# A change to a kernel

A Trainium2 kernel in Tile for eight cores. Each change is traced through the code before it is run; then its result is given, and at the end why.

## The inputs

From the reference program:

~~~python
D_MODEL = 1024
BATCH = 1
SEQ = 1024
DEPTH = 2
GROUP_WIDTH = D_MODEL // 2
D_MIX = 3 * GROUP_WIDTH
BLOCK = 128
RMS_EPS = 1e-6
NEG_INF = -1e30
MLA_HEADS = 8
MLA_NOPE_DIM = 64
MLA_ROPE_DIM = 32
MLA_QK_DIM = MLA_NOPE_DIM + MLA_ROPE_DIM
MLA_V_DIM = 64
MLA_Q_LORA = 256
MLA_KV_LORA = 128
ROPE_THETA = 10000.0
CONV_DIM = GROUP_WIDTH
CONV_WIDTH = 3
SWA_HEADS = 8
SWA_KV_HEADS = 2
SWA_GROUP = SWA_HEADS // SWA_KV_HEADS
SWA_HEAD_DIM = 64
SWA_WINDOW = 128
IN_SPLITS = (
    MLA_Q_LORA, MLA_KV_LORA, MLA_ROPE_DIM, GROUP_WIDTH,
    CONV_DIM, CONV_DIM, CONV_DIM, GROUP_WIDTH,
    SWA_HEADS * SWA_HEAD_DIM, SWA_KV_HEADS * SWA_HEAD_DIM,
    SWA_KV_HEADS * SWA_HEAD_DIM, GROUP_WIDTH,
)
IN_COLS = sum(IN_SPLITS)
kernel_name = "hymba_mla_shortconv_swa_hybrid"
_drawn_inputs = setup_float32
def setup_float32(seed: int = 0) -> dict:
    key = jax.random.key(0)
    ks = jax.random.split(key, 14)
    f32 = jnp.float32
    def nrm(k, shape, scale):
        return jax.random.normal(k, shape, f32) * scale
    def gain(k, n):
        return 1.0 + 0.02 * jax.random.normal(k, (DEPTH, n), f32)
    return {
        "x": jax.random.normal(ks[0], (BATCH, SEQ, D_MODEL), f32),
        "norm_g": gain(ks[1], D_MODEL),
        "w_in": nrm(ks[2], (DEPTH, D_MODEL, IN_COLS), D_MODEL ** -0.5),
        "mla_q_a_norm": gain(ks[3], MLA_Q_LORA),
        "mla_w_qb": nrm(ks[4], (DEPTH, MLA_Q_LORA, MLA_HEADS * MLA_QK_DIM), MLA_Q_LORA ** -0.5),
        "mla_kv_a_norm": gain(ks[5], MLA_KV_LORA),
        "mla_w_kvb": nrm(ks[6], (DEPTH, MLA_KV_LORA, MLA_HEADS * (MLA_NOPE_DIM + MLA_V_DIM)), MLA_KV_LORA ** -0.5),
        "mla_q_norm": gain(ks[7], MLA_QK_DIM),
        "mla_k_norm": gain(ks[8], MLA_QK_DIM),
        "conv_w": nrm(ks[9], (DEPTH, CONV_WIDTH, CONV_DIM), CONV_WIDTH ** -0.5),
        "swa_q_norm": gain(ks[10], SWA_HEAD_DIM),
        "swa_k_norm": gain(ks[11], SWA_HEAD_DIM),
        "swa_sinks": nrm(ks[12], (DEPTH, SWA_HEADS), 0.5),
        "w_out": nrm(ks[13], (DEPTH, D_MIX, D_MODEL), D_MIX ** -0.5),
    }
def setup_float32(seed=0):
    import zlib
    import numpy as np
    out = dict(_drawn_inputs(seed))
    spreads = {}
    factors = {'norm_g': 2.693,
     'mla_q_a_norm': 8.0,
     'mla_kv_a_norm': 8.0,
     'mla_q_norm': 8.0,
     'mla_k_norm': 8.0,
     'swa_q_norm': 8.0,
     'swa_k_norm': 8.0,
     'swa_sinks': 200.0}
    for name, (base, spread) in spreads.items():
        noise = np.random.default_rng([zlib.crc32(name.encode()), seed]).standard_normal(out[name].shape)
        drawn = base * np.exp(spread * noise) if base else spread * noise
        out[name] = __import__('jax').numpy.asarray(drawn.astype(out[name].dtype))
    for name, factor in factors.items():
        out[name] = (out[name] * factor).astype(out[name].dtype)
    return out
def setup_inputs():
    return {k: jnp.asarray(v).astype(jnp.bfloat16) for k, v in setup_float32(0).items()}
~~~

## The kernel

This version passes the check below. Parts that the changes do not touch are left out, as marked.

~~~python
import numpy as np
import ml_dtypes
import concourse.bass as bass
import concourse.tile as tile
from concourse import mybir
from concourse.libnrt import PhysicalAddress, get_dma_mask_from_physical, logical_to_physical_core_id
from concourse.kernels.custom_comms.operand import DstId, remote_transfer
A = mybir.AluOpType
F = mybir.ActivationFunctionType
BF = mybir.dt.bfloat16
H = mybir.dt.float16
F32 = mybir.dt.float32
X = mybir.AxisListType.X
# ... lines 14 to 20 left out
def _tables():
# ... lines 22 to 26 left out
    blk = np.zeros((128, 128), np.float32)
# ... lines 28 to 34 left out
    bias = np.zeros((4, 128, 4, 256), np.float32)
# ... lines 36 to 45 left out
    flag = np.repeat((np.arange(8) >= 2).astype(np.float32), 128)[:, None]
    t["rope"] = np.concatenate([co, co, -si, si, flag], axis=1).astype(np.float32)
    return t
class K:
    pass
def kernel(tc, ins, outs):
# ... lines 52 to 61 left out
    with ExitStack() as es:
        cp = es.enter_context(tc.sbuf_pool(name="const", bufs=1))
        wp = es.enter_context(tc.sbuf_pool(name="w", bufs=1))
        ap_ = es.enter_context(tc.sbuf_pool(name="act", bufs=1))
        sp = es.enter_context(tc.sbuf_pool(name="small", bufs=2))
        pp = es.enter_context(tc.psum_pool(name="ps", bufs=1))
        nc.scalar.preload_act_table_set("natural_log_exp_and_others")
        def psF(shape, dt=F32):
            return pp.tile(shape, dt, name="psF", tag="F", bufs=8)
        x_bf = ap_.tile([128, 1024], BF, name="x_bf")
# ... lines 72 to 77 stand in the diff
        ident16 = cp.tile([128, 128], H, name="ident16")
        nc.vector.tensor_copy(out=ident16[:], in_=ident)
        epst = cp.tile([128, 1], F32, name="epst")
        nc.vector.memset(epst[:], EPS)
        onec = cp.tile([128, 1], BF, name="onec")
        nc.vector.memset(onec[:], 1.0)
        rope = cp.tile([128, 65], F32, name="rope")
        flag = rope[:, 64:65]
        bias = [cp.tile([128, 4, 256], BF, name=f"bias{b}") for b in range(2)]
        W = [K(), K()]
        prev_dma = []
        def wload(out, in_, eng=None):
            d = (eng or nc.sync).dma_start(out=out, in_=in_)
            if len(prev_dma) >= 4:
                tc.add_manual_dep(d.ins, prev_dma[-4].ins.name,
# ... lines 93 to 96 left out
        def load_weights(l, part):
# ... lines 98 to 107 left out
            elif part == 1:
                w.sq = wp.tile([128, 8, 256], BF, name=f"wsq{l}", tag="wsq")
                w.skv = wp.tile([128, 8, 2, 64], BF, name=f"wskv{l}", tag="wskv")
                w.sg = wp.tile([128, 8, 256], BF, name=f"wsg{l}", tag="wsg")
                w.c = wp.tile([128, 8, 4, 256], BF, name=f"wc{l}", tag="wc")
                w.gm = wp.tile([128, 8, 512], BF, name=f"wgm{l}", tag="wgm", bufs=1)
# ... lines 114 to 132 left out
                    ld_gm()
            else:
                w.o = wp.tile([128, 8, 1024], BF, name=f"wo{l}", tag="wo", bufs=2)
                wo = w_out[l].rearrange("(c p) n -> p c n", p=128)
                wod = w_out[l].rearrange("(c q p) n -> p c q n", p=128, q=2)
                for i in range(2):
                    for q in range(2):
# ... lines 140 to 157 stand in the diff
            e.dma_start(out=S_.gc[:, :, 1], in_=ins["mla_k_norm"][:, 0:64].rearrange("l p -> p l"))
            for h in range(2):
                e.dma_start(out=S_.gs[64 * h:64 * h + 64, :, 0], in_=ins["swa_q_norm"].rearrange("l p -> p l"))
                e.dma_start(out=S_.gs[64 * h:64 * h + 64, :, 1], in_=ins["swa_k_norm"].rearrange("l p -> p l"))
            e.dma_start(out=S_.sink[:], in_=ins["swa_sinks"][:, bass.ds(par * 4, 4)].unsqueeze(0)
                        .to_broadcast([128, 2, 4]))
            for l in range(2):
# ... lines 165 to 170 stand in the diff
            cc, ss_ = rope[:, 0:32], rope[:, 32:64]
            gqf = cp.tile([128, 2, 32], F32, name="gqf")
            g.tensor_scalar(out=gqf[:], in0=S_.gq[:], scalar1=sc, scalar2=None, op0=A.mult)
            T4 = cp.tile([128, 2, 4, 32], F32, name="T4")
            for l in range(2):
                for i, src in ((0, gqf), (2, S_.gk)):
# ... lines 177 to 185 stand in the diff
            g.tensor_scalar(out=gcf[:], in0=S_.gc[:, :, 0], scalar1=sc, scalar2=None, op0=A.mult)
            g.tensor_tensor(out=gcol[0:64, :], in0=gcf[:], in1=S_.gc[:, :, 1], op=A.mult)
            gsw = cp.tile([128, 2], F32, name="gsw_")
            g.tensor_scalar(out=gsw[:], in0=S_.gs[:, :, 0], scalar1=0.125, scalar2=None, op0=A.mult)
            gsw2 = cp.tile([128, 2], F32, name="gsw2")
            g.tensor_tensor(out=gsw2[:], in0=gsw[:], in1=S_.gs[:, :, 1], op=A.mult)
            nsink = cp.tile([128, 2, 4], F32, name="nsink")
            for l in range(2):
                g.tensor_scalar(out=nsink[:, l, :].rearrange("p (h m) -> p h m", h=2),
                                in0=S_.sink[:, l, :].rearrange("p (m h) -> p h m", h=2), scalar1=-1.0, scalar2=None,
                                op0=A.mult)
            cwf = cp.tile([128, 2, 2, 3], F32, name="cwf")
            g.tensor_copy(out=cwf[:], in_=S_.cw[:])
# ... lines 199 to 205 stand in the diff
                w.cwf = cwf[:, l]
        def prep_diag(l):
            w = W[l]
            w.dg = cp.tile([128, 2, 3, 128], H, name=f"dg{l}", tag="dg")
            for m in range(2):
                for j in range(3):
                    nc.vector.tensor_scalar(out=w.dg[:, m, j, :], in0=ident16[:], scalar1=w.cwf[:, m, j:j + 1],
                                            scalar2=None, op0=A.mult)
# ... lines 214 to 227 left out
        def rsqrt(out_, in_, scale, bias_ap):
            t = sp.tile(list(in_.shape), F32, name="rs_t", tag=f"rs{in_.shape[-1]}")
            nc.scalar.activation(out=t[:], in_=in_, func=F.Ln, bias=bias_ap, scale=scale)
            nc.scalar.activation(out=out_, in_=t[:], func=F.Exp, scale=-0.5)
        def arms():
            for arm in tc.SwitchCoreId([POOL], n=512):
                me = arm.logical % 8
# ... lines 235 to 239 left out
        def low8(mask):
            bits = [b for b in range(16) if mask >> b & 1]
            assert len(bits) >= 8
            return sum(1 << b for b in bits[:8])
        def pair_send(name, dst, dst_slot, src_of):
            with tc.collective(replica_groups=GROUPS, shared_outs=[dst[:]], sems=1, stream="pair",
                               alternate_barrier_sems=True) as cc:
                for me, target, arm in arms():
                    tr = []
                    for d in range(2):
                        pa, mask = target((me & ~1) | d)
                        mask &= 0x00FF if d == (me & 1) else 0xFF00
                        assert mask.bit_count() == 8
                        tr.append(remote_transfer(dst_ids=[DstId(rid=pa.rid, pnc=pa.pnc)], dma_engine_mask=mask,
# ... lines 254 to 268 stand in the diff
                n = cc.remote_dma_broadcast_einops(dst[:], src[:], remote_sem=cc.sems[0], **pat)
                cc.wait_inc(cc.sems[0], n, acquire=[dst[:]])
        def gate(ps, shape, name):
            xc = ap_.tile(shape, H, name="gxc", tag="gxc", bufs=2)
            nc.vector.tensor_scalar(out=xc[:], in0=ps, scalar1=-40.0, scalar2=None, op0=A.max)
            t = ap_.tile(shape, F32, name="gt", tag="gt", bufs=1)
            nc.scalar.activation(out=t[:], in_=xc[:], func=F.Exp, scale=-1.0)
            nc.scalar.activation(out=t[:], in_=t[:], func=F.Ln, bias=1.0)
            s = ap_.tile(shape, H, name="gs16", tag="gs16", bufs=1)
            nc.scalar.activation(out=s[:], in_=t[:], func=F.Exp, scale=-1.0)
# ... lines 279 to 281 left out
        qkv_s = ap_.tile([128, 8, 258], H, name="qkv_s")
        nc.vector.memset(qkv_s[:, :, 256:258], 1.0)
        kTm = ap_.tile([128, 1024], H, name="kTm")
        nc.vector.memset(kTm[96:97, :], 1.0)
        tpar = nc.tensor.partition_id() % 2
        E_ = mybir.EngineType
        es.enter_context(tc.manual_schedule(engines={E_.PE, E_.Activation, E_.DVE, E_.Pool}))
        def gate_a(ps, shape):
            xc = ap_.tile(shape, H, name="gxc", tag="gxc", bufs=2)
            nc.vector.tensor_scalar(out=xc[:], in0=ps, scalar1=-40.0, scalar2=None, op0=A.max)
            return xc
        def gate_b(xc, shape):
            t = ap_.tile(shape, F32, name="gt", tag="gt", bufs=1)
            nc.scalar.activation(out=t[:], in_=xc[:], func=F.Exp, scale=-1.0)
            nc.scalar.activation(out=t[:], in_=t[:], func=F.Ln, bias=1.0)
            s = ap_.tile(shape, H, name="gs16", tag="gs16", bufs=1)
            nc.scalar.activation(out=s[:], in_=t[:], func=F.Exp, scale=-1.0)
            return s
        def gate_c(xc, s, shape, name):
            g = ap_.tile(shape, H, name=name, tag=name)
            nc.vector.tensor_tensor(out=g[:], in0=xc[:], in1=s[:], op=A.mult)
            return g
        warm = cp.tile([128, 512], H, name="warm")
        nc.vector.memset(warm[:], 0.0)
        def heat(n):
            pw = psF([128, 512])
# ... lines 308 to 313 stand in the diff
            ss = sp.tile([128, 2], F32, name="ss")
            xg_ = ap_.tile([128, 1024], H, name="xg_", tag="xg_")
            for n in range(2):
                sl = slice(n * 512, (n + 1) * 512)
                junk = ap_.tile([128, 512], BF, name="junk", tag="junk")
                nc.scalar.activation(out=junk[:], in_=x_cur[n], func=F.Square, accum_out=ss[:, n:n + 1])
                nc.vector.tensor_tensor(out=xg_[:, sl], in0=x_cur[n], in1=gx[:, l, sl], op=A.mult)
            sst = sp.tile([128, 1], F32, name="sst")
            nc.vector.tensor_tensor(out=sst[:], in0=ss[:, 0:1], in1=ss[:, 1:2], op=A.add)
            r = sp.tile([128, 1], F32, name="r")
# ... lines 324 to 327 left out
            for n in range(2):
                pt = psF([128, 4, 128])
                for k in range(4):
                    nc.tensor.matmul(pt[:, k, :], lhsT=xg_[:, (4 * n + k) * 128:(4 * n + k + 1) * 128], rhs=dr[:],
                                     start=True, stop=True)
                if n == 0:
                    nc.vector.tensor_copy(out=hown[:, 0:4], in_=pt[:])
                else:
                    nc.scalar.copy(out=hown[:, 4:8], in_=pt[:])
            h2 = ap_.tile([128, 2, 8, 128], H, name="h2", tag="h2")
# ... lines 338 to 343 stand in the diff
                for k in range(8):
                    nc.tensor.matmul(pl[:, m, :], lhsT=w.lat[:, k, m * 128:(m + 1) * 128], rhs=hown[:, k, :],
                                     start=(k == 0), stop=(k == 7))
            for m in (2, 0, 1):
                pl_mm(m)
            for k in range(8):
                nc.tensor.matmul(pm[:, 0:32], lhsT=hown[:, k, :], rhs=w.lat[:, k, 384:416],
                                 start=(k == 0), stop=(k == 7))
            lsq = ap_.tile([128, 3, 128], BF, name="lsq", tag="lsq")
            nc.scalar.activation(out=lsq[:], in_=pl[:], func=F.Square)
# ... lines 354 to 357 left out
            pg = None
            if l == 1:
                pg = psF([128, 512])
# ... lines 361 to 368 left out
            pkvs = [psF([128, 4, 128]) for n in range(2)]
# ... lines 370 to 384 left out
            nc.vector.tensor_scalar(out=eq[:], in0=mkr[:, 32:33], scalar1=EPS / 256, scalar2=EPS * EPS, op0=A.mult,
                                    op1=A.add)
            rkv = sp.tile([128, 1], F32, name="rkv")
            rsqrt(rkv[:], mkr[:, 33:34], 1.0 / 128, epst[:])
            kr2 = sp.tile([128, 32], F32, name="kr2")
            skr = sp.tile([128, 1], F32, name="skr")
            nc.scalar.activation(out=kr2[:], in_=mkr[:, 0:32], func=F.Square, accum_out=skr[:])
            sqk = ap_.tile([128, 8, 64], F32, name="sqk", tag="sqk")
            for n in range(2):
                nc.scalar.activation(out=sqk[:, 4 * n:4 * n + 4], in_=pkvs[n][:, :, 0:64], func=F.Square, scale=rkv[:])
# ... lines 395 to 400 stand in the diff
            nc.vector.tensor_tensor(out=ku[:, 0:16], in0=mkr[:, 16:32], in1=w.k2[:, 0:16], op=A.mult)
            nc.vector.tensor_tensor(out=ku[:, 16:32], in0=mkr[:, 0:16], in1=w.k2[:, 16:32], op=A.mult)
            nc.vector.tensor_tensor(out=kt[:], in0=kt[:], in1=ku[:], op=A.add)
            ek = sp.tile([128, 1], F32, name="ek")
            nc.vector.tensor_scalar(out=ek[:], in0=skr[:], scalar1=1.0 / 96, scalar2=EPS, op0=A.mult, op1=A.add)
            q1 = ap_.tile([128, 8, 32], F32, name="q1", tag="q1")
            q2 = ap_.tile([128, 8, 32], F32, name="q2", tag="q2")
            st = sp.tile([128, 16], F32, name="st")
            def qrope(n):
                hs = slice(4 * n, 4 * n + 4)
                nc.vector.tensor_tensor(out=q1[:, hs], in0=pqs[n][:, :, 64:96],
                                        in1=w.t1.unsqueeze(1).to_broadcast([128, 4, 32]), op=A.mult)
                nc.vector.tensor_tensor(out=q2[:, hs, 0:16], in0=pqs[n][:, :, 80:96],
                                        in1=w.t2[:, 0:16].unsqueeze(1).to_broadcast([128, 4, 16]), op=A.mult)
                nc.vector.tensor_tensor(out=q2[:, hs, 16:32], in0=pqs[n][:, :, 64:80],
                                        in1=w.t2[:, 16:32].unsqueeze(1).to_broadcast([128, 4, 16]), op=A.mult)
            qrope(0)
            nc.vector.tensor_reduce(out=st[:, 8:16], in_=sqk[:], axis=X, op=A.add)
            rk = sp.tile([128, 8], F32, name="rk")
            rsqrt(rk[:], st[:, 8:16], 1.0 / 96, ek[:])
            qrope(1)
# ... lines 422 to 430 stand in the diff
                hs = slice(4 * n, 4 * n + 4)
                nc.vector.tensor_tensor(out=qkv_s[:, hs, 96:160], in0=pkvs[n][:, :, 0:64],
                                        in1=rkk[:, hs].unsqueeze(2).to_broadcast([128, 4, 64]), op=A.mult)
            nc.vector.tensor_tensor(out=qkv_s[:, :, 160:192], in0=kt[:].unsqueeze(1).to_broadcast([128, 8, 32]),
                                    in1=rk[:].unsqueeze(2).to_broadcast([128, 8, 32]), op=A.mult)
            nc.vector.tensor_tensor(out=q1[:], in0=q1[:], in1=q2[:], op=A.add)
            for n in range(2):
                hs = slice(4 * n, 4 * n + 4)
                nc.vector.tensor_tensor(out=qkv_s[:, hs, 0:64], in0=pqs[n][:, :, 0:64],
                                        in1=rq[:, hs].unsqueeze(2).to_broadcast([128, 4, 64]), op=A.mult)
            nc.vector.tensor_tensor(out=qkv_s[:, :, 64:96], in0=q1[:],
# ... lines 442 to 447 stand in the diff
                                 rhs=h2[:, :, k, :], start=(k == 0), stop=(k == 7))
            ssk = ap_.tile([64, 256], BF, name="ssk", tag="ssk")
            nc.scalar.activation(out=ssk[:], in_=pk[0:64, 0:256], func=F.Square)
            pv = psF([128, 2, 64])
            for b in range(2):
                for k in range(8):
                    nc.tensor.matmul(pv[:, b, :], lhsT=h2[:, b, k, :], rhs=w.skv[:, k, 1, :], start=(k == 0),
                                     stop=(k == 7))
            nc.tensor.matmul(pk[0:64, 256:512], lhsT=blk[0:64, 0:64], rhs=ssk[:], start=True, stop=True)
            ha = ap_.tile([128, 196], H, name="ha", tag="ha")
            vS = ap_.tile([128, 3, 64], H, name="vS", tag="vS")
            nc.scalar.copy(out=vS[:, 1:3, :], in_=pv[:])
# ... lines 460 to 486 stand in the diff
            nc.vector.tensor_copy(out=ha[:, 192:196].rearrange("p (a b) -> p a b", a=2), in_=U[:, :, 256:258])
# ... lines 488 to 515 stand in the diff
                two = t >= 2
                nm = sp.tile([128, 2], H, name="nm", bufs=4)
                nm2 = sp.tile([128, 2, 2], F32, name="nm2") if two else None
                nms_[t] = nm
                for i in range(2):
                    qb = 2 * t + i
                    d0 = qb * 128
                    for kh in range(1 + two):
                        a = kh * 512
                        n = min(d0 + 128, a + 512) - a
                        ps = psF([128, 512])
# ... lines 527 to 534 left out
                        dst = nm2[:, kh, i:i + 1] if two else nm[:, i:i + 1]
# ... lines 536 to 545 left out
            def sexp(t):
                for jp in range(t + 1):
                    ps = psF([128, 512])
# ... lines 549 to 568 left out
            def pv_mm(t):
                po = psF([128, 2, 66])
                for i in range(2):
                    qb = 2 * t + i
                    for j in range(qb + 1):
                        c0 = 256 if j == 2 * t + 1 else (j % 2) * 256 + i * 128
                        nc.tensor.matmul(po[:, i, :], lhsT=pTs[t, j // 2][:, c0:c0 + 128], rhs=qkv[:, j, 192:258],
                                         start=(j == 0), stop=(j == qb))
                rl = sp.tile([128, 2, 1], F32, name="rl")
                nc.vector.reciprocal(out=rl[:], in_=po[:, :, 64:65])
                nc.vector.tensor_tensor(out=o_s[:, 2 * t:2 * t + 2, :], in0=po[:, :, 0:64],
# ... lines 580 to 586 stand in the diff
            sexp(3)
            smax(1)
            proj_mm(psg, w.sg, (1,))
# ... lines 590 to 739 stand in the diff
                        for me, target, arm in arms():
                            pa, mask = target(0)
                            cc.remote_dma_fused([remote_transfer(
                                dst_ids=[DstId(rid=pa.rid, pnc=pa.pnc)], dma_engine_mask=mask,
                                remote_sem=cc.sems[0].sem, src=x_new[:, sl], dst=xg[:, me, n, :])])
                            if me == 0:
                                tot = 0
# ... lines 747 to 749 left out
                                cc.wait_inc(cc.sems[0], tot, acquire=[xg[:, :, n, :]])
# ... lines 751 to 754 left out
~~~

## The check

Each version is built for the chip and then run in the instruction-level simulator with its race detector on. The run must end, and the outputs must be finite and agree with the reference within bounds. A version can fail by a data race, a semaphore race, a deadlock, NaN or inf, wrong values, a read of memory that it has not written, or a refusal by the build. The simulator fills memory that was never written with NaN and refuses most reads of bytes that still belong to an earlier tile. Tile gives a tile its slot at its first write; tiles of one tag take their slots in the order in which the code first writes them, while other ready work may be reordered; a deadlock over slots is found when the kernel is built.

## Change 1, to the kernel above

~~~diff
--- before.py
+++ after.py
@@ -72,6 +72,10 @@
         nc.sync.dma_start(out=x_bf[:], in_=x_in)
         gx = cp.tile([128, 2, 1024], BF, name="gx")
         nc.scalar.dma_start(out=gx[:, 0, :], in_=ins["norm_g"][0:1, :].to_broadcast([128, 1024]))
+        S_ = K()
+        S_.ga = cp.tile([128, 6], BF, name="ga")
+        nc.scalar.dma_start(out=S_.ga[:, 0:4], in_=ins["mla_q_a_norm"].rearrange("l (c p) -> p (l c)", p=128))
+        nc.scalar.dma_start(out=S_.ga[:, 4:6], in_=ins["mla_kv_a_norm"].rearrange("l p -> p l"))
         c128 = cp.tile([128, 4, 128], BF, name="c128")
         nc.scalar.dma_start(out=c128[:].rearrange("p a b -> p (a b)"), in_=D["c128"][:, :])
         ident, blk, maskq, maskt = (c128[:, i, :] for i in range(4))
@@ -140,18 +144,14 @@
                         wload(w.o[:, 2 * i + q], wod[:, bass.ds(2 + 2 * i + par, 1), q, :].rearrange("p c n -> p (c n)"))
                 for i in range(4):
                     wload(w.o[:, 4 + i], wo[:, i])
-        S_ = K()
         def load_small():
             e = nc.sync
-            S_.ga = cp.tile([128, 6], BF, name="ga")
             S_.gq = cp.tile([128, 2, 32], BF, name="gq")
             S_.gk = cp.tile([128, 2, 32], BF, name="gk")
             S_.gc = cp.tile([64, 2, 2], BF, name="gc")
             S_.cw = cp.tile([128, 2, 2, 3], BF, name="cw")
             S_.gs = cp.tile([128, 2, 2], BF, name="gs")
             S_.sink = cp.tile([128, 2, 4], BF, name="sink")
-            e.dma_start(out=S_.ga[:, 0:4], in_=ins["mla_q_a_norm"].rearrange("l (c p) -> p (l c)", p=128))
-            e.dma_start(out=S_.ga[:, 4:6], in_=ins["mla_kv_a_norm"].rearrange("l p -> p l"))
             e.dma_start(out=S_.gq[:], in_=ins["mla_q_norm"][:, 64:96].unsqueeze(0).to_broadcast([128, 2, 32]))
             e.dma_start(out=S_.gk[:], in_=ins["mla_k_norm"][:, 64:96].unsqueeze(0).to_broadcast([128, 2, 32]))
             e.dma_start(out=S_.gc[:, :, 0], in_=ins["mla_q_norm"][:, 0:64].rearrange("l p -> p l"))
@@ -165,6 +165,12 @@
                 for m in range(2):
                     e.dma_start(out=S_.cw[:, l, m, :],
                                 in_=ins["conv_w"][l][:, bass.ds(m * 128 + par * 256, 128)].rearrange("j p -> p j"))
+        def prep_lat():
+            gaf = cp.tile([128, 2, 3], F32, name="gaf")
+            nc.vector.tensor_copy(out=gaf[:, :, 0:2], in_=S_.ga[:, 0:4].rearrange("p (l c) -> p l c", l=2))
+            nc.vector.tensor_copy(out=gaf[:, :, 2], in_=S_.ga[:, 4:6])
+            for l in range(2):
+                W[l].glf = gaf[:, l, :]
         def prep_small():
             sc = float(96 ** -0.5)
             g = nc.gpsimd
@@ -177,9 +183,6 @@
                     g.tensor_tensor(out=T4[:, l, i, :], in0=src[:, l, :], in1=cc, op=A.mult)
                     g.tensor_tensor(out=T4[:, l, i + 1, 0:16], in0=src[:, l, 16:32], in1=ss_[:, 0:16], op=A.mult)
                     g.tensor_tensor(out=T4[:, l, i + 1, 16:32], in0=src[:, l, 0:16], in1=ss_[:, 16:32], op=A.mult)
-            gaf = cp.tile([128, 2, 3], F32, name="gaf")
-            g.tensor_copy(out=gaf[:, :, 0:2], in_=S_.ga[:, 0:4].rearrange("p (l c) -> p l c", l=2))
-            g.tensor_copy(out=gaf[:, :, 2], in_=S_.ga[:, 4:6])
             gcol = cp.tile([96, 2], F32, name="gcol")
             g.memset(gcol[64:96, :], 1.0)
             gcf = cp.tile([64, 2], F32, name="gcf")
@@ -199,7 +202,6 @@
             for l in range(2):
                 w = W[l]
                 w.t1, w.t2, w.k1, w.k2 = (T4[:, l, i, :] for i in range(4))
-                w.glf = gaf[:, l, :]
                 w.gcol = gcol[:, l:l + 1]
                 w.gsw = gsw2[:, l:l + 1]
                 w.nsink = nsink[:, l, :]
@@ -254,15 +256,16 @@
                                                   remote_sem=cc.sems[0].sem, src=src_of(d), dst=dst_slot(me & 1)))
                     cc.remote_dma_fused(tr)
                 cc.wait_inc(cc.sems[0], 16, acquire=[dst[:]], expected_ns=2500)
-        def one_send(dst, src, to, stream):
+        def one_send(dst, src, to, stream, wide=False):
             with tc.collective(replica_groups=GROUPS, shared_outs=[dst[:]], sems=1, stream=stream,
                                alternate_barrier_sems=True) as cc:
                 for me, target, arm in arms():
                     pa, mask = target(to(me))
+                    assert not wide or mask.bit_count() == 16
                     cc.remote_dma_fused([remote_transfer(
-                        dst_ids=[DstId(rid=pa.rid, pnc=pa.pnc)], dma_engine_mask=low8(mask),
+                        dst_ids=[DstId(rid=pa.rid, pnc=pa.pnc)], dma_engine_mask=mask if wide else low8(mask),
                         remote_sem=cc.sems[0].sem, src=src[:], dst=dst[:])])
-                cc.wait_inc(cc.sems[0], 8, acquire=[dst[:]], expected_ns=2500)
+                cc.wait_inc(cc.sems[0], 16 if wide else 8, acquire=[dst[:]], expected_ns=2500)
         def chip(dst, src, **pat):
             with tc.collective(replica_groups=GROUPS, shared_outs=[dst[:]], sems=1, stream="chip",
                                alternate_barrier_sems=True) as cc:
@@ -308,6 +311,7 @@
             for _ in range(n):
                 nc.tensor.matmul(pw[:], lhsT=warm[:, 0:128], rhs=warm[:], start=True, stop=True)
         heat(10)
+        prep_lat()
         x_cur = [x_bf[:, 0:512], x_bf[:, 512:1024]]
         for l in range(2):
             w = W[l]
@@ -338,6 +342,8 @@
             pair_send("h", h2, lambda s: h2[:, s], lambda d: hown[:])
             if l == 0:
                 prep_small()
+            else:
+                xg = wp.tile([128, 8, 2, 512], BF, name="xg", tag="wo", bufs=2)
             pl = psF([128, 3, 128])
             pm = psF([128, 64])
             def pl_mm(m):
@@ -395,6 +401,9 @@
             sqq = ap_.tile([128, 8, 96], F32, name="sqq", tag="sqq")
             for n in range(2):
                 nc.scalar.activation(out=sqq[:, 4 * n:4 * n + 4], in_=pqs[n][:], func=F.Square)
+            for n in range(2):
+                nc.scalar.activation(out=qkv_s[:, 4 * n:4 * n + 4, 192:256], in_=pkvs[n][:, :, 64:128], func=F.Copy,
+                                     scale=rkv[:])
             kt = sp.tile([128, 32], F32, name="kt")
             ku = sp.tile([128, 32], F32, name="ku")
             nc.vector.tensor_tensor(out=kt[:], in0=mkr[:, 0:32], in1=w.k1, op=A.mult)
@@ -422,9 +431,6 @@
             nc.vector.tensor_reduce(out=st[:, 0:8], in_=sqq[:], axis=X, op=A.add)
             rq = sp.tile([128, 8], F32, name="rq")
             rsqrt(rq[:], st[:, 0:8], 1.0 / 96, eq[:])
-            for n in range(2):
-                nc.scalar.activation(out=qkv_s[:, 4 * n:4 * n + 4, 192:256], in_=pkvs[n][:, :, 64:128], func=F.Copy,
-                                     scale=rkv[:])
             rkk = sp.tile([128, 8], F32, name="rkk")
             nc.vector.tensor_scalar(out=rkk[:], in0=rk[:], scalar1=rkv[:], scalar2=None, op0=A.mult)
             for n in range(2):
@@ -442,6 +448,77 @@
                                     in1=rq[:].unsqueeze(2).to_broadcast([128, 8, 32]), op=A.mult)
             qkv = ap_.tile([128, 8, 258], H, name="qkv", tag="qkv")
             chip(qkv, qkv_s, rearrange="R p S f -> S p R f")
+            def proj_mm(pc, wt, ms=(0, 1)):
+                for m in ms:
+                    for k in range(8):
+                        nc.tensor.matmul(pc[:, m], lhsT=wt[:, k, m * 128:(m + 1) * 128], rhs=h2[:, :, k, :],
+                                         start=(k == 0), stop=(k == 7))
+            def ptile():
+                return psF([128, 2, 2, 128])
+            def fl(pc):
+                return pc[:].rearrange("p m b c -> p m (b c)")
+            yo = ap_.tile([128, 2, 4, 128], H, name="yo", tag="yo")
+            SW = {}
+            def swa1(b):
+                nms = sp.tile([128, 4], F32, name="nms")
+                pss = [psF([128, 2, 256]) for i in range(2)]
+                for i in range(2):
+                    nc.tensor.matmul(pss[i][:], lhsT=ident, rhs=bias[b][:, 2 * i:2 * i + 2, :], start=True, stop=False)
+                for m in range(2):
+                    for i in range(2):
+                        lo = 64 * i
+                        nc.tensor.matmul(pss[i][:, m, :], lhsT=qT2[lo:lo + 64, m, b, :],
+                                         rhs=kT[lo:lo + 64, b * 128:b * 128 + 256], start=False, stop=(m == 1))
+                for i in range(2):
+                    ps = pss[i]
+                    nc.vector.tensor_reduce(out=nms[:, 2 * i:2 * i + 2], in_=ps[:], axis=X, op=A.max, negate=True)
+                nc.vector.tensor_tensor(out=nms[:], in0=nms[:], in1=w.nsink, op=A.min)
+                tmp = sp.tile([128, 4], F32, name="tmps")
+                nc.vector.tensor_tensor(out=tmp[:], in0=nms[:], in1=w.nsink, op=A.subtract)
+                ls = sp.tile([128, 4], F32, name="ls")
+                p = ap_.tile([128, 4, 256], H, name="pswa", tag="pswa")
+                for hh in range(4):
+                    nc.scalar.activation(out=p[:, hh, :], in_=pss[hh // 2][:, hh % 2, :], func=F.Exp,
+                                         bias=nms[:, hh:hh + 1], accum_out=ls[:, hh:hh + 1])
+                es_ = sp.tile([128, 4], F32, name="es_")
+                nc.scalar.activation(out=es_[:], in_=tmp[:], func=F.Exp)
+                SW[b] = (p, ls, es_)
+            def swa1b(b):
+                p, ls, es_ = SW[b]
+                nc.vector.tensor_tensor(out=ls[:], in0=ls[:], in1=es_[:], op=A.add)
+                rls = sp.tile([128, 4], F32, name="rls")
+                nc.vector.reciprocal(out=rls[:], in_=ls[:])
+                dl = ap_.tile([128, 4, 128], H, name="dl", tag="dl")
+                for s in range(4):
+                    nc.vector.tensor_scalar(out=dl[:, s, :], in0=ident16[:], scalar1=rls[:, s:s + 1], scalar2=None,
+                                            op0=A.mult)
+                SW[b] = (p, dl)
+            def swa2(b):
+                p, dl = SW[b]
+                pTs_ = ap_.tile([128, 8, 128], H, name="pTs_", tag="pTs_")
+                for g in range(2):
+                    pt = psF([128, 4, 128])
+                    for i in range(4 * g, 4 * g + 4):
+                        nc.tensor.matmul(pt[:, i % 4, :], lhsT=p[:, i // 2, (i % 2) * 128:(i % 2) * 128 + 128],
+                                         rhs=dl[:, i // 2, :], start=True, stop=True)
+                    if g == 0:
+                        nc.vector.tensor_copy(out=pTs_[:, 0:4], in_=pt[:])
+                    else:
+                        nc.scalar.copy(out=pTs_[:, 4:8], in_=pt[:])
+                SW[b] = pTs_
+            def swa3(b):
+                pTs_ = SW[b]
+                po = psF([128, 2, 128])
+                for hi in range(2):
+                    for m in range(2):
+                        for kb in range(2):
+                            nc.tensor.matmul(po[64 * hi:64 * hi + 64, m, :], lhsT=vS[:, b + kb, :],
+                                             rhs=pTs_[:, 2 * (2 * hi + m) + kb, :], start=(kb == 0), stop=(kb == 1))
+                SW[b] = po
+            def swa4(b):
+                po = SW[b]
+                nc.vector.tensor_tensor(out=yo[:, b, 2:4, :], in0=po[:], in1=gsw[:, :, b * 128:(b + 1) * 128],
+                                        op=A.mult)
             pk = psF([128, 512])
             for k in range(8):
                 nc.tensor.matmul(pk[0:64, 0:256].rearrange("p (a b) -> p a b", a=2), lhsT=w.skv[:, k, 0, :],
@@ -460,27 +537,27 @@
             nc.scalar.copy(out=ha[:, 128:192], in_=pv[:, 1, :])
             rsk = ap_.tile([64, 256], F32, name="rsk", tag="rsk")
             rsqrt(rsk[:], pk[0:64, 256:512], 1.0, epst[0:64, :])
-            def proj_mm(pc, wt, ms=(0, 1)):
-                for m in ms:
-                    for k in range(8):
-                        nc.tensor.matmul(pc[:, m], lhsT=wt[:, k, m * 128:(m + 1) * 128], rhs=h2[:, :, k, :],
-                                         start=(k == 0), stop=(k == 7))
-            def ptile():
-                return psF([128, 2, 2, 128])
-            def fl(pc):
-                return pc[:].rearrange("p m b c -> p m (b c)")
-            U = ap_.tile([128, 2, 260], H, name="U", tag="U")
-            pc2 = ptile()
-            proj_mm(pc2, w.c[:, :, 2, :])
-            csb = ap_.tile([128, 2, 256], H, name="csb", tag="csb")
-            nc.scalar.copy(out=csb[:], in_=fl(pc2))
             kT = ap_.tile([128, 384], H, name="kT", tag="kT")
             for hf in range(2):
                 nc.vector.tensor_tensor(out=kT[64 * hf:64 * hf + 64, 128:384], in0=pk[0:64, 0:256], in1=rsk[:],
                                         op=A.mult)
             nc.vector.tensor_copy(out=ha[:, 0:128], in_=kT[:, 256:384])
-            if l == 1:
-                gmx = gate_a(pg[:], [128, 512])
+            psq = ptile()
+            proj_mm(psq, w.sq)
+            ssq = ap_.tile([128, 2, 256], BF, name="ssq", tag="ssq")
+            nc.scalar.activation(out=ssq[:], in_=fl(psq), func=F.Square)
+            U = ap_.tile([128, 2, 260], H, name="U", tag="U")
+            pc2 = ptile()
+            proj_mm(pc2, w.c[:, :, 2, :])
+            pmq = psF([128, 2, 256])
+            nc.tensor.matmul(pmq[:], lhsT=blk, rhs=ssq[:], start=True, stop=True)
+            rsq_ = ap_.tile([128, 2, 256], F32, name="rsq_", tag="rsq_")
+            rsqrt(rsq_[:].rearrange("p a b -> p (a b)"), pmq[:].rearrange("p a b -> p (a b)"), 1.0, epst[:])
+            qT2 = ap_.tile([128, 2, 2, 128], H, name="qT2", tag="qT2")
+            nc.vector.scalar_tensor_tensor(out=qT2[:].rearrange("p a b c -> p a (b c)"), in0=fl(psq), scalar=w.gsw,
+                                           in1=rsq_[:], op0=A.mult, op1=A.mult)
+            csb = ap_.tile([128, 2, 256], H, name="csb", tag="csb")
+            nc.scalar.copy(out=csb[:], in_=fl(pc2))
             pc0 = ptile()
             proj_mm(pc0, w.c[:, :, 0, :])
             nc.vector.tensor_tensor(out=U[:, :, 2:258], in0=fl(pc0), in1=csb[:], op=A.mult)
@@ -488,28 +565,33 @@
             hl = ap_.tile([128, 196], H, name="hl", tag="hl")
             one_send(hl, ha, lambda me: (me + 2) % 8, "pair")
             if l == 1:
-                gms = gate_b(gmx, [128, 512])
-                gm = gate_c(gmx, gms, [128, 512], "gm")
-            psq = ptile()
-            proj_mm(psq, w.sq)
-            ssq = ap_.tile([128, 2, 256], BF, name="ssq", tag="ssq")
-            nc.scalar.activation(out=ssq[:], in_=fl(psq), func=F.Square)
+                nc.gpsimd.memset(xg[:], 0.0)
+                gmx = gate_a(pg[:], [128, 512])
+            swa1(1)
+            swa1b(1)
             qT = ap_.tile([128, 1024], H, name="qT", tag="qT")
-            for hf in range(2):
+            ptq = psF([128, 1024], H)
+            ptk = psF([128, 1024], H)
+            def tr(dst, c0, b0):
+                for b in range(b0, b0 + 4):
+                    nc.tensor.transpose(dst[0:96, b * 128:(b + 1) * 128], qkv[:, b, c0:c0 + 96], ident16[:])
+            def ev(dst, src, hf, g):
                 cs = slice(hf * 512, (hf + 1) * 512)
-                pt = psF([128, 1024], H)
-                for b in range(4):
-                    nc.tensor.transpose(pt[0:96, b * 128:(b + 1) * 128], qkv[:, 4 * hf + b, 0:96], ident16[:])
-                for b in range(4):
-                    nc.tensor.transpose(pt[0:96, 512 + b * 128:512 + (b + 1) * 128], qkv[:, 4 * hf + b, 96:192],
-                                        ident16[:])
-                nc.vector.tensor_scalar(out=qT[0:96, cs], in0=pt[0:96, 0:512], scalar1=w.gcol, scalar2=None,
-                                        op0=A.mult)
-                nc.scalar.copy(out=kTm[0:96, cs], in_=pt[0:96, 512:1024])
-            pmq = psF([128, 2, 256])
-            nc.tensor.matmul(pmq[:], lhsT=blk, rhs=ssq[:], start=True, stop=True)
-            rsq_ = ap_.tile([128, 2, 256], F32, name="rsq_", tag="rsq_")
-            rsqrt(rsq_[:].rearrange("p a b -> p (a b)"), pmq[:].rearrange("p a b -> p (a b)"), 1.0, epst[:])
+                if g == "q":
+                    nc.vector.tensor_scalar(out=dst[0:96, cs], in0=src[0:96, cs], scalar1=w.gcol, scalar2=None,
+                                            op0=A.mult)
+                elif hf:
+                    nc.vector.tensor_copy(out=dst[0:96, cs], in_=src[0:96, cs])
+                else:
+                    nc.scalar.copy(out=dst[0:96, cs], in_=src[0:96, cs])
+            tr(ptk, 96, 0)
+            tr(ptk, 96, 4)
+            tr(ptq, 0, 4)
+            tr(ptq, 0, 0)
+            ev(kTm, ptk, 0, "k")
+            ev(kTm, ptk, 1, "k")
+            ev(qT, ptq, 1, "q")
+            ev(qT, ptq, 0, "q")
             o_s = ap_.tile([128, 8, 64], H, name="o_s", tag="o_s")
             nms_ = {}
             def smax(t):
@@ -580,7 +662,6 @@
                                         in1=rl[:].to_broadcast([128, 2, 64]), op=A.mult)
             psg = ptile()
             smax(3)
-            qT2 = ap_.tile([128, 2, 2, 128], H, name="qT2", tag="qT2")
             proj_mm(psg, w.sg, (0,))
             smax(2)
             aug(3)
@@ -590,150 +671,89 @@
             aug(2)
             sexp(2)
             smax(0)
+            swa2(1)
             pv_mm(3)
             aug(1)
             sexp(1)
-            nc.vector.scalar_tensor_tensor(out=qT2[:].rearrange("p a b c -> p a (b c)"), in0=fl(psq), scalar=w.gsw,
-                                           in1=rsq_[:], op0=A.mult, op1=A.mult)
+            sgx = gate_a(fl(psg), [128, 2, 256])
+            swa3(1)
             pv_mm(2)
             aug(0)
             sexp(0)
-            sgx = gate_a(fl(psg), [128, 2, 256])
+            sgs = gate_b(sgx, [128, 2, 256])
+            nc.vector.tensor_copy(out=kT[:, 0:128], in_=hl[:, 0:128])
+            nc.vector.tensor_copy(out=vS[:, 0, :], in_=hl[:, 128:192])
+            nc.vector.tensor_scalar(out=U[:, :, 0:2], in0=hl[:, 192:196].rearrange("p (a b) -> p a b", a=2),
+                                    scalar1=flag, scalar2=None, op0=A.mult)
             pv_mm(1)
             pc3 = ptile()
             proj_mm(pc3, w.c[:, :, 3, :], (0,))
             pv_mm(0)
             o_r = ap_.tile([128, 8, 64], H, name="o_r", tag="o_r")
             chip(o_r, o_s, rearrange="R p S f -> S p R f")
-            sgs = gate_b(sgx, [128, 2, 256])
+            swa1(0)
+            gsw = gate_c(sgx, sgs, [128, 2, 256], "gswa")
+            swa4(1)
             proj_mm(pc3, w.c[:, :, 3, :], (1,))
-            nc.vector.tensor_copy(out=kT[:, 0:128], in_=hl[:, 0:128])
-            nc.vector.tensor_copy(out=vS[:, 0, :], in_=hl[:, 128:192])
-            nc.vector.tensor_scalar(out=U[:, :, 0:2], in0=hl[:, 192:196].rearrange("p (a b) -> p a b", a=2),
-                                    scalar1=flag, scalar2=None, op0=A.mult)
+            cgx = gate_a(fl(pc3), [128, 2, 256])
+            cgs = gate_b(cgx, [128, 2, 256])
             if l == 0:
                 prep_diag(0)
-            yo = ap_.tile([128, 2, 4, 128], H, name="yo", tag="yo")
-            SW = {}
-            def swa1(b):
-                nms = sp.tile([128, 4], F32, name="nms")
-                pss = [psF([128, 2, 256]) for i in range(2)]
-                for i in range(2):
-                    ps = pss[i]
-                    nc.tensor.matmul(ps[:], lhsT=ident, rhs=bias[b][:, 2 * i:2 * i + 2, :], start=True, stop=False)
-                    lo = 64 * i
-                    for m in range(2):
-                        nc.tensor.matmul(ps[:, m, :], lhsT=qT2[lo:lo + 64, m, b, :],
-                                         rhs=kT[lo:lo + 64, b * 128:b * 128 + 256], start=False, stop=(m == 1))
-                    nc.vector.tensor_reduce(out=nms[:, 2 * i:2 * i + 2], in_=ps[:], axis=X, op=A.max, negate=True)
-                nc.vector.tensor_tensor(out=nms[:], in0=nms[:], in1=w.nsink, op=A.min)
-                tmp = sp.tile([128, 4], F32, name="tmps")
-                nc.vector.tensor_tensor(out=tmp[:], in0=nms[:], in1=w.nsink, op=A.subtract)
-                ls = sp.tile([128, 4], F32, name="ls")
-                p = ap_.tile([128, 4, 256], H, name="pswa", tag="pswa")
-                for hh in range(4):
-                    nc.scalar.activation(out=p[:, hh, :], in_=pss[hh // 2][:, hh % 2, :], func=F.Exp,
-                                         bias=nms[:, hh:hh + 1], accum_out=ls[:, hh:hh + 1])
-                es_ = sp.tile([128, 4], F32, name="es_")
-                nc.scalar.activation(out=es_[:], in_=tmp[:], func=F.Exp)
-                SW[b] = (p, ls, es_)
-            def swa2(b):
-                p, ls, es_ = SW[b]
-                nc.vector.tensor_tensor(out=ls[:], in0=ls[:], in1=es_[:], op=A.add)
-                rls = sp.tile([128, 4], F32, name="rls")
-                nc.vector.reciprocal(out=rls[:], in_=ls[:])
-                dl = ap_.tile([128, 4, 128], H, name="dl", tag="dl")
-                for s in range(4):
-                    nc.vector.tensor_scalar(out=dl[:, s, :], in0=ident16[:], scalar1=rls[:, s:s + 1], scalar2=None,
-                                            op0=A.mult)
-                pTs_ = ap_.tile([128, 8, 128], H, name="pTs_", tag="pTs_")
-                for g in range(2):
-                    pt = psF([128, 4, 128])
-                    for i in range(4 * g, 4 * g + 4):
-                        nc.tensor.matmul(pt[:, i % 4, :], lhsT=p[:, i // 2, (i % 2) * 128:(i % 2) * 128 + 128],
-                                         rhs=dl[:, i // 2, :], start=True, stop=True)
-                    if g == 0:
-                        nc.vector.tensor_copy(out=pTs_[:, 0:4], in_=pt[:])
-                    else:
-                        nc.scalar.copy(out=pTs_[:, 4:8], in_=pt[:])
-                SW[b] = pTs_
-            def swa3(b):
-                pTs_ = SW[b]
-                po = psF([128, 2, 128])
-                for hi in range(2):
-                    for m in range(2):
-                        for kb in range(2):
-                            nc.tensor.matmul(po[64 * hi:64 * hi + 64, m, :], lhsT=vS[:, b + kb, :],
-                                             rhs=pTs_[:, 2 * (2 * hi + m) + kb, :], start=(kb == 0), stop=(kb == 1))
-                nc.vector.tensor_tensor(out=yo[:, b, 2:4, :], in0=po[:], in1=gsw[:, :, b * 128:(b + 1) * 128],
-                                        op=A.mult)
-            swa1(1)
-            gsw = gate_c(sgx, sgs, [128, 2, 256], "gswa")
             pc1 = ptile()
-            proj_mm(pc1, w.c[:, :, 1, :], (0,))
-            swa2(1)
-            cgx = gate_a(fl(pc3), [128, 2, 256])
-            proj_mm(pc1, w.c[:, :, 1, :], (1,))
-            swa1(0)
-            swa3(1)
-            cgs = gate_b(cgx, [128, 2, 256])
+            proj_mm(pc1, w.c[:, :, 1, :])
+            swa1b(0)
             py = psF([128, 2, 256])
             for m in range(2):
                 for j in range(3):
                     nc.tensor.matmul(py[:, m, :], lhsT=w.dg[:, m, j, :], rhs=U[:, m, j:j + 256], start=(j == 0),
                                      stop=(j == 2))
+            sgc = gate_c(cgx, cgs, [128, 2, 256], "sgc")
+            gb = ap_.tile([128, 2, 256], H, name="gb", tag="gb")
+            nc.vector.tensor_tensor(out=gb[:], in0=fl(pc1), in1=sgc[:], op=A.mult)
+            swa2(0)
+            for m in range(2):
+                nc.vector.tensor_tensor(out=yo[:, :, m, :], in0=py[:, m, :].rearrange("p (b c) -> p b c", b=2),
+                                        in1=gb[:, m, :].rearrange("p (b c) -> p b c", b=2), op=A.mult)
             if l == 0:
                 pg = psF([128, 512])
                 gm_mm(0, 8)
-            swa2(0)
-            sgc = gate_c(cgx, cgs, [128, 2, 256], "sgc")
-            gb = ap_.tile([128, 2, 256], H, name="gb", tag="gb")
-            nc.vector.tensor_tensor(out=gb[:], in0=fl(pc1), in1=sgc[:], op=A.mult)
-            for m in range(2):
-                nc.vector.tensor_tensor(out=yo[:, :, m, :], in0=py[:, m, :].rearrange("p (b c) -> p b c", b=2),
-                                        in1=gb[:, m, :].rearrange("p (b c) -> p b c", b=2), op=A.mult)
+                gmx = gate_a(pg[:], [128, 512])
+            gms = gate_b(gmx, [128, 512])
             swa3(0)
+            swa4(0)
+            gm = gate_c(gmx, gms, [128, 512], "gm")
+            ym = ap_.tile([128, 512], H, name="ym", tag="ym")
+            nc.vector.tensor_tensor(out=ym[:], in0=o_r[:].rearrange("p a b -> p (a b)"), in1=gm[:], op=A.mult)
             prt = ap_.tile([128, 1024], H, name="prt", tag="prt")
             oth = ap_.tile([128, 1024], H, name="oth", tag="oth")
+            pps = [psF([128, 512]) for n in range(2)]
+            for cs in ((0, 1), (2, 3)):
+                for n in range(2):
+                    sl = slice(n * 512, (n + 1) * 512)
+                    for c in cs:
+                        nc.tensor.matmul(pps[n][:], lhsT=yo[:, bass.ds(1 - tpar, 1), c, :].rearrange("p a b -> p (a b)"),
+                                         rhs=w.o[:, c, sl], start=(c == 0), stop=(c == 3))
             for n in range(2):
                 sl = slice(n * 512, (n + 1) * 512)
-                pp_ = psF([128, 512])
-                for c in range(4):
-                    nc.tensor.matmul(pp_[:], lhsT=yo[:, bass.ds(1 - tpar, 1), c, :].rearrange("p a b -> p (a b)"),
-                                     rhs=w.o[:, c, sl], start=(c == 0), stop=(c == 3))
-                nc.scalar.copy(out=oth[:, sl], in_=pp_[:])
-            one_send(prt, oth, lambda me: me ^ 1, "pair")
-            if l == 0:
-                gmx = gate_a(pg[:], [128, 512])
-                gms = gate_b(gmx, [128, 512])
-                gm = gate_c(gmx, gms, [128, 512], "gm")
-            ym = ap_.tile([128, 512], H, name="ym", tag="ym")
-            nc.vector.tensor_tensor(out=ym[:], in0=o_r[:].rearrange("p a b -> p (a b)"), in1=gm[:], op=A.mult)
-            pout = [psF([128, 512]) for n in range(2)]
-            for n in range(2):
-                sl = slice(n * 512, (n + 1) * 512)
-                for c in range(4):
-                    nc.tensor.matmul(pout[n][:], lhsT=yo[:, bass.ds(tpar, 1), c, :].rearrange("p a b -> p (a b)"),
-                                     rhs=w.o[:, c, sl], start=(c == 0), stop=False)
+                nc.scalar.copy(out=oth[:, sl], in_=pps[n][:])
+            one_send(prt, oth, lambda me: me ^ 1, "pair", wide=True)
             pt = psF([128, 4, 128], H)
             for i in range(4):
                 nc.tensor.transpose(pt[:, i, :], ym[:, i * 128:(i + 1) * 128], ident16[:])
             ymT = ap_.tile([128, 4, 128], H, name="ymT", tag="ymT")
             nc.vector.tensor_copy(out=ymT[:], in_=pt[:])
-            if l == 1:
-                xg = wp.tile([128, 8, 2, 512], BF, name="xg", tag="wc")
-                for i in range(8):
-                    nc.vector.memset(xg[:, i], 0.0)
             xr = ap_.tile([128, 1024], F32, name="xr", tag="xr")
+            x_new = ap_.tile([128, 1024], F32 if l == 0 else BF, name=f"x_new{l}", tag="x_new")
             for n in range(2):
                 sl = slice(n * 512, (n + 1) * 512)
+                po_ = psF([128, 512])
+                for c in range(4):
+                    nc.tensor.matmul(po_[:], lhsT=yo[:, bass.ds(tpar, 1), c, :].rearrange("p a b -> p (a b)"),
+                                     rhs=w.o[:, c, sl], start=(c == 0), stop=False)
+                for c in range(4):
+                    nc.tensor.matmul(po_[:], lhsT=ymT[:, c, :], rhs=w.o[:, 4 + c, sl], start=False, stop=(c == 3))
                 nc.vector.tensor_tensor(out=xr[:, sl], in0=x_cur[n], in1=prt[:, sl], op=A.add)
-            x_new = ap_.tile([128, 1024], F32 if l == 0 else BF, name=f"x_new{l}", tag="x_new")
-            for n in range(2):
-                sl = slice(n * 512, (n + 1) * 512)
-                for c in range(4):
-                    nc.tensor.matmul(pout[n][:], lhsT=ymT[:, c, :], rhs=w.o[:, 4 + c, sl], start=False, stop=(c == 3))
-                nc.vector.tensor_tensor(out=x_new[:, sl], in0=pout[n][:], in1=xr[:, sl], op=A.add)
+                nc.vector.tensor_tensor(out=x_new[:, sl], in0=po_[:], in1=xr[:, sl], op=A.add)
                 if l == 1:
                     with tc.collective(replica_groups=GROUPS, shared_outs=[xg[:, :, n, :]], sems=1, stream="fin",
                                        alternate_barrier_sems=True) as cc:
~~~

### Trace

1. Hunks in order.
- Loads of `S_.ga` move to the scalar queue at the top.
- `load_small` loses them.
- `prep_lat` makes `gaf` (const pool, VectorE) and sets `glf` for both layers. `prep_small` loses that work.
- `one_send` gains `wide`: full mask, wait of 16.
- `prep_lat()` is called before the layer loop.
- Layer 1 `xg` takes tag "wo", `bufs=2`, instead of "wc".
- The V activations into `qkv_s[..192:256]` move up.
- The helpers and `yo` move up. swa is cut into `swa1`, `swa1b`, `swa2`, `swa3`, `swa4`.
- `psq`/`qT2` move before `pc2`. The memset of `xg` goes to GpSimd. `ptq`/`ptk` replace the two `pt` tiles.
- The attention section is interleaved anew.
- The tail: `pps` matmuls are split by `cs`, the send is wide, and one loop does `po_`, `xr` and `x_new` per half.

2. Who writes `glf`? `prep_lat` writes `gaf[:, :, 0:2]` from `ga[:, 0:4]` viewed as [128,2,2], and `gaf[:, :, 2]` from `ga[:, 4:6]`. Both sources are loaded by the two scalar DMAs printed above. The shapes agree, and the call stands before `for l in range(2)`. `W = [K(), K()]` already exists there.

3. Is a wait of 16 met by the wide send? `pair_send` asks `mask.bit_count() == 8` after masking either half, for `d` equal to self and to the peer, and waits 16 for two arrivals. Each engine therefore counts one, and the peer's unmasked mask has 16 bits if the new assert holds; both halves are shown to have 8 for the peer across cores. The target is `me ^ 1`, so every core receives one transfer of 16. The count is right.

4. `xg` in "wo": [128,8,2,512] BF is 16384 bytes per partition, and `w.o` [128,8,1024] BF is 16384 too. Two slots hold `w.o` of layers 0 and 1. `xg` is the third user, and its memset needs layer 0's output matmuls done, which precede layer 1's `h2`. If the hidden load of `w.o` for layer 1 came later instead, a slot would still serve each. GpSimd writes SBUF only, so the operand is legal. No blockage here.

5. V activations: `rkv` is computed before `sqk`, and `pkvs` is already read there. ScalarE reads PSUM and writes SBUF. Columns 192:256 do not meet the memset ones at 256:258. This is sound.

6. `swa1(1)`: does it read anything not yet there? `kT[.., 128:384]` is the slice for b=1, and it is written by the two multiplies. `qT2` is now written before `csb`. `vS[:,1:3]` is copied from `pv`. `hl` is not needed for b=1. For b=0, `kT[:,0:128]`, `vS[:,0]` and `U[:,:,0:2]` are copied from `hl` before `swa1(0)`. The two groups lie in `pss[0]` and `pss[1]`, two banks, so the start of one does not clear the other's bits (the Trainium skill's PSUM page: a zero region is the one bank). This closes on the separate tiles.

7. `ev(kTm, ptk, 0)` on ScalarE and `ev(kTm, ptk, 1)` on VectorE read one bank. The PSUM page makes such reads a collision if simultaneous. Both go through one tile, and Tile serializes two engines on one bank within a tensor, so they do not overlap. The transposes write H into an H tile of 2048 bytes, one bank, with even unit runs.

8. PSUM slots, eight. Layer 1 up to `swa1(1)`: `pg`, `pk`, `pv`, `psq`, `pc2`, `pmq`, `pc0`, `pss` x2 make nine. `pk` and `pv` are released by ScalarE and VectorE work that needs nothing after `pc0`. A long holder later is `swa3(1)`'s `po`, kept until `swa4(1)`. Across it lie `pc3`, two `pss` and the transient `pv_mm` tiles, whose readers precede `swa4(1)` on VectorE. There are fewer than eight that wait on later work. No cycle is visible.

9. Gate tags. Layer 1 `gxc` (two slots): `gmx`, `sgx`, then `cgx`, which needs `sgx` released by `gate_c(sgx, ...)`, and that stands before it. `gs16` (one slot): `sgs` is read by that same `gate_c` before `cgs`, and `cgs` is read by `sgc` before `gms`. In layer 0 `gmx` comes after `sgc`. All orders work. `pswa`, `dl` and `pTs_` likewise: each b=1 reader precedes the b=0 writer.

10. The tail. `pps` reads `yo` after `swa4(0)`, and c=0 starts while c=3 stops in each bank. Next is the fused loop:
`xr = ap_.tile(...)`, `x_new = ap_.tile([128, 1024], F32 if l == 0 else BF, name=f"x_new{l}", tag="x_new")`. The pool is `name="act", bufs=1`, so the tag has one slot for both layers. What holds it in layer 1? The residual `x_cur` of layer 1 must be layer 0's result. The assignment is among the left-out lines, but `x_new` of layer 0 is the only printed tile that carries the sum, and `x_cur` starts as `x_bf`.

11. Old order: both `xr` halves read `x_cur[0]` and `x_cur[1]` in a first loop, and only afterwards did `x_new` get its first write. New order in layer 1 on VectorE:
- n=0: `xr[:, 0:512]` reads `x_cur[0]`.
- n=0: `x_new[:, 0:512]` is written, the first write of `x_new1`, which asks for the slot.
- n=1: `xr[:, 512:1024]` reads `x_cur[1]`, the second half of `x_new0`.

The slot goes free only when every accessor of `x_new0` is done, among them the n=1 `xr`. That instruction stands behind the n=0 write on VectorE.

12. Can VectorE reorder them? `tc.manual_schedule(engines={E_.PE, E_.Activation, E_.DVE, E_.Pool})` covers VectorE, so its instructions keep code order. Even with freedom, the collective for n=0 sits between them, but that alone would not force the order; the manual schedule does. Does layer 0 have the trouble? No: there `x_cur` lies in `x_bf`, and `x_new0` is the tag's first tile.

13. Could the two tiles share the slot by halves? A slot is per tile, not per column range, and the dtypes differ (4096 against 2048 bytes). Column disjointness gives no release.

14. Weighing. Steps 2 to 9 leave no fault. Steps 10 to 12 give a cycle certain on every schedule: the first write of `x_new1` waits for the release of `x_new0`, which waits for the n=1 `xr` behind it on the same engine. It should show when the kernel is built, as a slot deadlock. The one residual doubt is the hidden assignment of `x_cur`. The forecast is deadlock.

Verdict before the run: it deadlocks (chance of passing: 4 in 100).

### Result

The version deadlocked.

~~~text
concourse.bass_interp.DeadlockException: Deadlock detected!
Tile x_new1_4829 (needed by I-4840, InstTensorTensor from kernel.py::756) is waiting for a slot of tag 'x_new' of pool 'act' (bufs=1); all of that tag's slots are held by x_new0_2549.
If the tiles on a line above must be live at the same time, raise bufs= for their tag or give some of them another tag.
Core 0, ins I-4845, BassTileSwitchBlock from kernel.py::235 deadlocked waiting for instruction I-4840, InstTensorTensor from kernel.py::756 to complete in instruction I-4845
Core 0, ins I-5422, InstDMACopy from kernel.py::771 deadlocked waiting for instruction I-5258, InstRemoteWaitInc from kernel.py::770 to complete in instruction I-5422
Core 0, ins I-5422, InstDMACopy from kernel.py::771 deadlocked waiting for instruction I-5409, InstRemoteWaitInc from kernel.py::770 to complete in instruction I-5422
Core 0, ins I-5422, InstDMACopy from kernels/tile_own_13ba1039e
~~~

## Trying a fix

Steps 10 to 12 found it: `x_new1_4829` is layer 1's `x_new`, its first write is I-4840, and `x_new0_2549` holds the one slot. I-4845 and both I-5422 waits follow from that; the last line is cut. Both `xr` reads must precede that write.

~~~diff
--- before.py
+++ after.py
@@ -744,4 +744,7 @@
             nc.vector.tensor_copy(out=ymT[:], in_=pt[:])
             xr = ap_.tile([128, 1024], F32, name="xr", tag="xr")
+            for n in range(2):
+                sl = slice(n * 512, (n + 1) * 512)
+                nc.vector.tensor_tensor(out=xr[:, sl], in0=x_cur[n], in1=prt[:, sl], op=A.add)
             x_new = ap_.tile([128, 1024], F32 if l == 0 else BF, name=f"x_new{l}", tag="x_new")
             for n in range(2):
@@ -753,5 +756,4 @@
                 for c in range(4):
                     nc.tensor.matmul(po_[:], lhsT=ymT[:, c, :], rhs=w.o[:, 4 + c, sl], start=False, stop=(c == 3))
-                nc.vector.tensor_tensor(out=xr[:, sl], in0=x_cur[n], in1=prt[:, sl], op=A.add)
                 nc.vector.tensor_tensor(out=x_new[:, sl], in0=po_[:], in1=xr[:, sl], op=A.add)
                 if l == 1:
~~~

Both `xr` halves now stand before the first write of `x_new1` in VectorE's kept order, so the last readers of `x_new0` finish and the slot comes free. No tile is added and no bytes or counts change; the matmuls, the wide send and the per-half final sends stay. What remains is a fault that the deadlock hid, in the wide send, in `xg` on tag "wo" or in the reordered attention; the printed code shows none. Chance of passing: 88 in 100.

The patched version passed the check.

The pass confirms that both `xr` adds ahead of the first write of `x_new1` cure the deadlock; the patched version was not run on a chip. The cause's "Both `xr` reads must precede that write" holds only while the tag keeps one slot: the message also offers more `bufs=` or another tag, and neither was tried. Given up is only the `xr` add's place in the fused loop, so the n=0 sum now stands behind both adds.

## Why change 1 failed

The rule is in the stated check: a tile gets its slot at its first write, and `ap_` has `bufs=1`, so tag "x_new" has one slot for both layers. Before the change a separate `xr` loop protected it: every read of `x_cur` there stood ahead of the first write of `x_new`. The assignment of `x_cur` is left out, but the repair bears it out, since the n=1 `xr` add is the only read that it moves ahead of that write.

On a chip. The build stops while the instructions are being ordered, so no program exists and nothing reaches a chip.

The trace in hindsight. The forecast was right, and by the reported cause: steps 10 to 12 decided it. Step 10 rested on the left-out assignment of `x_cur`, and the slot holder in the message agrees with it. Step 8's "make nine" adds up but leaves tiles out: the order also holds `pl`, `pm`, `pqs` and `pkvs`, so the list is not the full succession. Its "whose readers precede `swa4(1)` on VectorE" holds for the `pv_mm` tiles but not for `pc3`, whose `gate_a` stands after `swa4(1)`, and the tiles of `aug(0)` and `sexp(0)` are missing from what lies across `po`. Its "No cycle is visible" and step 4's guess on the hidden `w.o` load fit the patched version, which keeps those lines and passed. Step 3's 16-bit mask is likewise settled by that pass, though not by the step's argument: `pair_send` masks the peer's mask with 0xFF00 alone and a core's own with 0x00FF, so it does not show 8 bits in both halves of the peer's mask. Step 1 is loose in "`psq`/`qT2` move before `pc2`": `psq` does, but `qT2` is written after the `pc2` matmuls and before `csb`.

To carry over. When loops that read an old tile and write its successor are fused, and both share a tag with one slot, check that no read of the old tile stands behind the successor's first write on an engine that keeps code order, or waits for that write in another way.
